# Transformer layers with FFN, compressed and selected attention, and retention

A Trainium2 kernel in Tile, and a series of changes to it. Each change is traced through the code, then its result is given.

Weights stream from HBM through the four-part `raw` tile, are split into high and low float32r halves in the `wh`/`wl` buffers, and are multiplied on TensorE by `mm3`. `compress` runs 128 steps in eight pairs: `cx_split` prepares page rows two steps ahead, three PSUM banks accumulate each pair, and a `cpost` generator finishes it. Generators such as `cpost`, `x_scale`, `x_parts` and `sample` are interleaved with the main loop by a modelled clock in `tick` and `until`, so the clock fixes the order in which instructions are issued. SBUF is shared through one-buffer tags and through `x_rings`, which hand out rooms in turn, and background tasks take the banks `x0` to `x3` through `hold` and `drop`. Semaphores derived from tile accesses order the data, and a new tile in a slot waits until the previous tile's last access is done.

## The inputs

The reference program's inputs, by name, type and shape:

~~~text
x_prompt: float32 [1, 256, 2048]
x_sample: float32 [8, 8, 2048]
state_ret: float32 [1, 8, 4, 128, 256]
cache_nsa_kv: float32 [1, 160, 128, 4, 2, 128]
cache_win: float32 [1, 8, 512, 2, 2, 128]
page_table: int32 [8, 16]
ffn1_w_up: float32 [1, 2048, 11264]
ffn1_w_down: float32 [1, 5632, 2048]
ln1_g: float32 [1, 2048]
ln1_b: float32 [1, 2048]
w_in: float32 [1, 2048, 5656]
w_out: float32 [1, 2048, 2048]
ret_gn_g: float32 [1, 1024]
ret_gn_b: float32 [1, 1024]
cmp_pos_k: float32 [1, 32, 128]
cmp_w1_k: float32 [1, 32, 128, 256]
cmp_w2_k: float32 [1, 256, 128]
cmp_pos_v: float32 [1, 32, 128]
cmp_w1_v: float32 [1, 32, 128, 256]
cmp_w2_v: float32 [1, 256, 128]
ln2_g: float32 [1, 2048]
ln2_b: float32 [1, 2048]
ffn2_w_up: float32 [1, 2048, 11264]
ffn2_w_down: float32 [1, 5632, 2048]
ln3_g: float32 [1, 2048]
ln3_b: float32 [1, 2048]
~~~

## The kernel

This version passes the check below. Parts that the changes do not touch are left out, as marked.

~~~python
import math
import numpy as np
import concourse.bass as bass
import concourse.tile as tile
from concourse import mybir
F32 = mybir.dt.float32
F32R = mybir.dt.float32r
I32 = mybir.dt.int32
AF = mybir.ActivationFunctionType
ALU = mybir.AluOpType
AX = mybir.AxisListType
D = 2048
KT = 16
NT = 320
DFF = 5632
FT = 44
ALPHA = 2.0 ** 0.25
EPS = 1e-5
NEG = -1.0e30
SCALE = 128.0 ** -0.5
PAST = 2048
NTMP = 5
def pack_cols(w, groups):
    k = w.shape[0]
    out = []
    for g in groups:
        cols = np.concatenate([w[:, a:b] for a, b in g], axis=1)
        out.append(cols.reshape(k // 256, 2, 128, cols.shape[1]).transpose(0, 2, 1, 3))
    a = np.stack(out)
    return np.ascontiguousarray(a.reshape(-1, 128, 2 * a.shape[-1]))
def up_groups():
    return [[(s * 256, s * 256 + 256), (DFF + s * 256, DFF + s * 256 + 256)] for s in range(22)]
def vec_tiles(v):
    return v.reshape(-1, 128).T
# ... lines 35 to 72 left out
def log_gamma():
    return np.log1p(-np.exp2(np.float32(-5.0) - np.arange(4, dtype=np.float32)))
def state_decay():
    p, lg = np.arange(128)[:, None], log_gamma()[None, :]
    sds = np.where(p < 64, np.exp(lg * (7.0 - p % 8)), 0.0)
    return np.concatenate([np.exp(lg * (127.0 - p)), sds], axis=1).astype(np.float32)
def constants():
    f = np.float32
    pos = np.concatenate([np.arange(256), np.tile(PAST + np.arange(8), 8)]).astype(f)
# ... lines 82 to 109 left out
    sum4 = np.tile(np.eye(32), (4, 1))
    idx30 = np.tile(np.arange(30.0), (128, 1))
# ... lines 112 to 130 left out
    def cat(parts):
        return np.ascontiguousarray(np.concatenate([np.asarray(x).reshape(128, -1) for x in parts], axis=1).astype(f))
    return {"c1": cat(c1), "c2": cat(c2), "ident": np.eye(128, dtype=f)}
C1 = dict(ct=320, st=320, tri=128, cm=128, cs=128, wm=8, mn=16, cover=32, hm=24, sum4=32, selt=512, idx30=30, roff=4)
C2 = dict(dmt=512, dms=256, dec=544, own=8, selx=128)
LG = [math.log1p(-2.0 ** (-5.0 - h)) for h in range(4)]
class Builder:
    def __init__(self, nc, tc, I, O, sb, ps):
        self.nc, self.tc, self.I, self.O, self.sb, self.ps = nc, tc, I, O, sb, ps
        self.clock = 0.0
        self.kn_done = self.gates_done = self.pc_done = self.b_done = self.vn_done = False
        self.mixed = self.rv_all = self.win_done = self.slc_done = self.ln2_begun = False
        self.aside = self.rows_split = self.compressed = False
        self.a_count = self.b_groups = self.in_flight = self.posts = self.x_done = 0
        self.bg = []
        self.free, self.held = ["x0", "x1", "x2", "x3"], {}
        self.n = 0
    def t(self, shape, tag, dt=F32, bufs=1):
        self.n += 1
        return self.sb.tile(shape, dt, name=f"{tag}_{self.n}", tag=tag, bufs=bufs)
    def p(self, tag, bufs=1):
        self.n += 1
        return self.ps.tile([128, 512], F32, name=f"{tag}_{self.n}", tag=tag, bufs=bufs)
    def x_room(self, k, shape, dt=F32):
        self.n += 1
        return self.x_rings[k].tile(shape, dt, name=f"x{k}_{self.n}")
    def hold(self):
        while not self.free:
            yield lambda: bool(self.free)
        tag = self.free.pop(0)
        ps = self.p(tag)
        self.held[id(ps)] = tag, ps
        return ps
    def drop(self, ps):
        self.free.append(self.held.pop(id(ps))[0])
    def mm(self, out, lhsT, rhs, start, stop, us):
        self.nc.tensor.matmul(out, lhsT, rhs, start=start, stop=stop)
        self.clock += us
    def mm3(self, out, wh, wl, xh, xl, start, stop, us=0.136):
        mm = self.nc.tensor.matmul
        mm(out, wh, xh, start=start, stop=False)
        mm(out, wh, xl, start=False, stop=False)
        mm(out, wl, xh, start=False, stop=stop)
        self.clock += 3 * us
    def split(self, hi, lo, src):
        self.nc.scalar.activation(hi, src, AF.Copy)
        self.nc.vector.tensor_tensor(lo, src, hi.bitcast(F32), op=ALU.subtract)
    def spawn(self, gen, delay=0.0):
        self.bg.append([self.clock + delay, gen, None])
    def ready(self):
        return [a for a in self.bg if a[2] is None or a[2]()]
    def tick(self, limit=2):
        for task in self.ready():
            if task[0] <= self.clock and limit:
                self.step(task)
                limit -= 1
    def step(self, task):
        self.bg.remove(task)
        try:
            d = next(task[1])
        except StopIteration:
            return
        task[2] = d if callable(d) else None
        task[0] = self.clock + (0.0 if callable(d) else d)
        self.bg.append(task)
    def until(self, cond):
        while not cond():
            task = min(self.ready(), key=lambda a: a[0])
            self.clock = max(self.clock, task[0])
            self.step(task)
    def drain(self):
        self.until(lambda: not self.bg)
    def main(self, gen):
        for _ in gen:
            self.tick()
    def wstream(self, aps):
        self.wq, self.n_dma, self.n_split, self.n_used = aps, 0, 0, 0
        self.w_limit, self.ahead = 0, 2
        self.raws, self.halves = {}, {}
        self.raw = self.t([128, 4, 1024], "raw")
    def w_load(self):
        r = self.raw[:, self.n_dma % 4]
        self.nc.sync.dma_start(out=r, in_=self.wq[self.n_dma])
        self.raws[self.n_dma] = r
        self.n_dma += 1
    def w_feed(self):
        while True:
            if self.n_dma < min(self.w_limit, len(self.wq)) and self.n_dma - self.n_split < 4 \
                    and self.n_dma < self.n_used + self.ahead + 4:
                self.w_load()
            elif self.n_split < min(self.n_used + self.ahead, self.n_dma):
                self.w_split()
            else:
                break
# ... lines 225 to 232 left out
    def w_next(self):
        self.n_used += 1
        self.w_feed()
        assert self.n_used <= self.n_split, (self.n_used, self.n_split)
        return self.halves.pop(self.n_used - 1)
# ... lines 238 to 267 left out
    def x_split(self, q):
        for kt in (2 * q, 2 * q + 1):
            self.split(self.xh[kt], self.xl[kt], self.xraw[q][:, kt % 2])
    def start_pre(self, c):
        if c < 6:
            self.x_split(c + 2)
        elif c == 7:
            self.constants()
    def x_rhs(self, kt):
        return self.xh[kt], self.xl[kt]
    def g_slot(self, f):
        return (f // 6, f % 6) if f < 36 else (6 + (f - 36) // 4, (f - 36) % 4)
    def window_copy(self, s):
        if 2 <= s < 10:
            self.nc.sync.dma_start(out=self.O["wold"][s - 2], in_=self.I["cwin"][s - 2, 8:512])
# ... lines 283 to 299 left out
    def ffn_down(self, coef, hook=None):
# ... lines 301 to 314 left out
        for sw in range(4):
            def rhs(kt):
                i, r = self.g_slot(kt)
                return rg[sw, i][0][:, r], rg[sw, i][1][:, r]
            def pre(c):
                part(22 * sw + c + 2)
                if sw == 0 and c == 4:
                    self.act_table(AF.Sqrt)
                if hook and sw == 3:
                    hook(c)
            yield from self.sweep(FT, rhs, lambda j, ps: self.ln_evac(sw, j, ps), pre)
    def ln_begin(self, coef, banks, spawn=True):
        ln = self.t([128, 3, NT], "ln")
        self.acc_d, self.acc_q, self.shift = ln[:, 0], ln[:, 1], ln[:, 2]
# ... lines 329 to 356 left out
    def put_aside(self, m):
        if self.aside:
            self.nc.sync.dma_start(out=self.x_aside[:, m], in_=self.d[m])
# ... lines 360 to 378 left out
    def ln_shift(self):
# ... lines 380 to 390 left out
        for m in list(range(4, KT)) + list(range(4)):
            nc.vector.tensor_tensor(self.d[m], self.d[m], self.shift, op=ALU.subtract)
            if m == KT - 1:
                self.ln_shifted = True
# ... lines 395 to 398 left out
    def act_table(self, func):
        self.nc.scalar.activation(self.small()[:, 0:1], self.eps[:, 0:1], func)
    def ln_sum(self):
        i = self.ln_n
        for ps, src in zip(self.ln_sums, self.ln_last[i - 1] if i else (self.acc_d, self.acc_q)):
            self.mm(ps[:, :NT], self.ones, src, i == 0, i == 4, 0.54)
        self.ln_n += 1
    def ln_stats(self, eps, ahead=4):
        nc = self.nc
        p1, p2 = self.ln_sums
        while self.ln_n < 5:
            self.ln_sum()
        self.ln_last = []
        self.dl, self.rs = self.acc_d, self.acc_q
        self.free += self.ln_banks
        nc.scalar.activation(self.dl, p1[:, :NT], AF.Copy, scale=0.125)
        sq = self.t([128, NT], "t", bufs=NTMP)
        nc.scalar.activation(sq, p1[:, :NT], AF.Square, scale=0.125)
        var = self.t([128, NT], "t", bufs=NTMP)
        nc.vector.scalar_tensor_tensor(var, p2[:, :NT], 0.125, sq, op0=ALU.mult, op1=ALU.subtract)
        std = self.t([128, NT], "t", bufs=NTMP)
        nc.scalar.activation(std, var, AF.Sqrt, bias=self.eps[:, eps:eps + 1])
        for m in range(ahead):
            d = self.d[m]
            (nc.gpsimd if m else nc.vector).tensor_tensor(d, d, self.dl, op=ALU.subtract)
        self.ln_ahead = ahead
        nc.vector.reciprocal(self.rs, std)
    def ln_scale(self, m, shared=True):
        nc, d = self.nc, self.d[m]
        if m >= self.ln_ahead:
            nc.vector.tensor_tensor(d, d, self.dl, op=ALU.subtract)
        (nc.gpsimd if shared and m % 3 else nc.vector).tensor_tensor(d, d, self.rs, op=ALU.mult)
    def ln_affine(self, m, col, y):
        self.nc.scalar.activation(y, self.d[m], AF.Identity, bias=self.vecs[:, col + KT + m:col + KT + m + 1],
                                  scale=self.vecs[:, col + m:col + m + 1])
    def ln_tiles(self, col):
        y = {}
        for step in range(KT + 2):
            if step < KT:
                self.ln_scale(step)
            m = step - 1
            if 0 <= m < KT:
                y[m] = self.t([128, NT], "t", bufs=NTMP)
                self.ln_affine(m, col, y[m])
            m = step - 2
            if m >= 0:
                self.xl[m] = self.x_room(1, [128, NT], F32R)
                self.split(self.xh[m], self.xl[m], y.pop(m))
            yield 1.3
    def constants(self):
# ... lines 449 to 478 left out
    def chunks(self, name):
        a = self.I[name]
        return [a[i] for i in range(a.shape[0])]
    def pages(self, outs, name, b, j):
        a = b * 16 + j
        _, at = self.nc.values_load_multi_w_load_instructions(
            self.pts[0:1, a:a + len(outs)], engines=(mybir.EngineType.SP,), min_val=0, max_val=159,
            skip_runtime_bounds_check_because="a page table holds pages of the pool")
        for out, v in zip(outs, at):
            self.nc.sync.dma_start(out=out, in_=self.I[name][bass.ds(v, 1)].rearrange("o p f -> (o p) f"))
# ... lines 489 to 520 left out
    def cw_load(self, kind, i):
        r = self.chunk[:, 1024 * (i % 2):1024 * (i % 2) + 1024]
        self.nc.sync.dma_start(out=r, in_=self.I["cw1" + "kv"[kind]][i])
        return r
    def cw_split(self, i, r):
        if self.cw[i] is None:
            self.cw[i] = self.t([128, 2, 1024], f"G{i}", F32R)
        self.split(self.cw[i][:, 0], self.cw[i][:, 1], r)
    def cw_sum(self, out, r):
        a = r.rearrange("p (s h f) -> p s h f", s=2, h=2)
        self.nc.gpsimd.tensor_tensor(out.rearrange("p (s f) -> p s f", s=2), a[:, :, 0], a[:, :, 1], op=ALU.add)
    def sums_room(self, i):
        return self.sums[:, 512 * i:512 * i + 512] if i < 4 else self.work[:, 512 * (i % 2):512 * (i % 2) + 512]
    def cs_split(self, i, r):
        if i < 6 and self.cs[i] is None:
            t = self.t([128, 2, 512], ("wh0", "wl0", "wh1", "wl1", "wh2", "wl2")[i], F32R)
            self.cs[i] = (t[:, 0], t[:, 1])
        self.split(*self.cs[i], r)
    def cx_load(self, kb, first, last):
        odd, b = divmod(kb % 4, 2)
        for j in range(first, last, 4):
            outs = []
            for k in range(j, min(j + 4, last)):
                room = self.rooms[odd][b]
                room, k = (room[0], k) if len(room) == 1 else (room[k // 8], k % 8)
                outs.append(room[:, 256 * k:256 * k + 256])
            self.pages(outs, ("pkc", "pvc")[kb // 8], kb % 8, j)
    def cx_ring(self, n):
        return [self.rr[n % 3][:, 768 * k:768 * k + 768].rearrange("p (t c) -> p t c", t=3) for k in range(2)]
    def cx_split(self, n):
        pair, s = divmod(n, 16)
        hi, lo = self.cx_ring(n)
        both = self.t([128, NT], "t", bufs=NTMP)[:, 0:256]
        at, src = 0, []
        for room in self.rooms[pair % 2]:
            for x in room:
                x = x.rearrange("p (g r s c) -> p r g s c", r=2, s=16, c=8)[:, :, :, s]
                c = slice(at, at + 8 * x.shape[2])
                self.nc.gpsimd.tensor_tensor(both[:, c].rearrange("p (g c) -> p g c", c=8), x[:, 0], x[:, 1], op=ALU.add)
                src.append((x, c))
                at = c.stop
        for x, c in src:
            view = lambda t: t[:, 0:2, c].rearrange("p t (g c) -> p t g c", c=8)
            self.split(view(hi), view(lo), x)
        self.split(hi[:, 2], lo[:, 2], both)
    def compress(self):
        raw = {}
        for n in range(128):
            pair, s = divmod(n, 16)
            if n == 0:
                self.rr_rest()
            if n < 126:
                self.cx_split(n + 2)
                self.rows_split = n == 125
            p, k = divmod(n - 13, 16)
            if 0 <= p < 6 and k < 8:
                self.cx_load(2 * p + 4 + k // 4, 4 * (k % 4), 4 * (k % 4) + 4)
            if n == 2:
                self.cx_load(3, 8, 16)
            if n in (0, 1, 3, 5, 7, 9):
                i = n // 2 + 3 if n else 2
                room = self.sums_room(i)
                if i > 5:
                    self.cw_sum(room, self.chunk[:, 1024 * (i % 2):1024 * (i % 2) + 1024])
                self.cs_split(i, room)
            if n in (32, 40):
                raw[n // 8 - 4] = self.cw_load(1, n // 8 - 4)
            if s == 0:
                banks = {6: ("x0", "m0", "m3"), 7: ("x2", "x3", "x1")}
                acc = [self.p(t) for t in banks.get(pair, ("x2", "x3", "m1") if pair % 2 else ("x0", "x1", "m0"))]
                if pair == 7:
                    self.free = ["x0"]
            i, s2 = divmod(s, 2)
            hi, lo = self.cx_ring(n)
            for t in range(3):
                for f in range(2):
                    if t < 2:
                        o = (2 * s2 + 1 - t) * 256 + 128 * f
                        wh, wl = (self.cw[i][:, k, o:o + 128] for k in range(2))
                    else:
                        o = s2 * 256 + 128 * f
                        wh, wl = (self.cs[i][k][:, o:o + 128] for k in range(2))
                    self.mm3(acc[t][:, 256 * f:256 * f + 256], wh, wl, hi[:, t], lo[:, t], s == 0 and f == 0,
                             s == 15 and f == 1, 0.11)
                yield
            i, step = divmod(n - 49, 3)
            if 0 <= i < 8 and step == 0:
                r = raw.pop(i)
                self.cw_sum(self.vsum, r)
                self.cw_split(i, r)
                if i < 6:
                    raw[i + 2] = self.cw_load(1, i + 2)
            elif 0 <= i < 8 and step == 1:
                self.cs_split(i, self.vsum)
            if s == 15:
                self.posts += 1
                self.spawn(self.cpost(pair, acc), 0.3 if pair < 7 else 10.0)
            if n == 112:
                self.w_limit, self.ahead = len(self.wq), 0
                self.w_feed()
                self.x_back(0, 12)
            elif n == 117:
                self.spawn(self.x_scale())
            elif n in (118, 123):
                self.ahead += 1
                self.w_feed()
        self.compressed = True
    def x_back(self, first, last):
        for m in range(first, last, 2):
            d = self.x_room(0, [128, 2, NT])
            self.nc.sync.dma_start(out=d, in_=self.x_aside[:, m:m + 2])
            self.d[m:m + 2] = d[:, 0], d[:, 1]
    def gelu(self, hs, u, wait=0.0):
        nc = self.nc
        nc.vector.tensor_scalar(u, u, 0.044715, 1.0, op0=ALU.mult, op1=ALU.add)
        nc.vector.tensor_tensor(u, u, hs, op=ALU.mult)
        yield wait
        nc.scalar.activation(u, u, AF.Tanh, scale=math.sqrt(2.0 / math.pi))
        yield wait
        nc.vector.scalar_tensor_tensor(u, u, 1.0, hs, op0=ALU.add, op1=ALU.mult)
    def cpost(self, pair, acc):
        nc = self.nc
        kind, b = pair // 4, 2 * (pair % 4)
        work = self.work if pair < 7 else self.t([128, 1024], "r0")
        y, u = work[:, 0:512], work[:, 512:1024]
        w2 = self.cw2[kind]
        po = (yield from self.hold()) if pair == 7 else self.p("m2")
        rows = y.rearrange("p (m r v) -> p r m v", r=2, v=2)
        two = lambda a: a.rearrange("p (m v) -> p m v", v=2)
        for f in range(2):
            q, p, c = (a[:, 256 * f:256 * f + 256] for a in acc)
            nc.scalar.activation(u[:, 0:256], q, AF.Copy)
            yield 1.0
            nc.vector.tensor_tensor(rows[:, 1, 0:127], two(p[:, 0:254]), two(u[:, 2:256]), op=ALU.add)
            nc.scalar.activation(rows[:, 1, 127:128], two(p[:, 254:256]), AF.Copy)
            yield 0.6
            nc.vector.tensor_tensor(u[:, 0:256], p, u[:, 0:256], op=ALU.add)
            nc.vector.tensor_tensor(rows[:, 0], two(c), two(u[:, 0:256]), op=ALU.subtract)
            if pair == 7 and f:
                self.free += ["x2", "x3", "x1"]
            yield 1.5
            pc = self.posc[:, 2 * kind + f:2 * kind + f + 1]
            nc.scalar.activation(u, y, AF.Square, bias=pc)
            nc.scalar.activation(y, y, AF.Identity, bias=pc)
            yield 1.5
            yield from self.gelu(y, u, 1.5)
            yield 2.0
            if kind == 0:
                self.mm(po, w2[:, f], u, f == 0, f == 1, 0.86)
            else:
                for k in range(4):
                    g = u[:, 256 * (k // 2):256 * (k // 2) + 256].rearrange("p (n v) -> p n v", v=2)[:, :, k % 2]
                    self.mm(po[:, 128 * k:128 * k + 128], g, w2[:, f], f == 0 and k == 0, f == 1 and k == 3, 0.22)
        if kind == 0:
            nc.scalar.activation(y.rearrange("p (b v n) -> p b n v", b=2, v=2),
                                 po.rearrange("p (b n v) -> p b n v", b=2, v=2), AF.Copy, scale=0.5)
        else:
            nc.scalar.activation(y, po, AF.Copy, scale=0.5)
        if pair == 7:
            self.drop(po)
        nc.gpsimd.dma_start(out=self.c_aside[:, kind, 256 * b:256 * b + 512], in_=y)
        self.posts -= 1
        if pair == 7:
            self.kc, self.vc = (self.t([128, 8, 256], f"K{k}") for k in range(2))
            for k, t in enumerate((self.kc, self.vc)):
                nc.gpsimd.dma_start(out=t.rearrange("p b c -> p (b c)"), in_=self.c_aside[:, k])
            self.kc = self.kc.rearrange("p b (v n) -> p b v n", v=2)
    def rope(self, ps, dst, scale=None):
        nc = self.nc
        sw = self.t([128, NT], "t", bufs=NTMP)
        sc = 1.0 if scale is None else scale
        nc.scalar.activation(sw[0:64], ps[64:128], AF.Copy, scale=sc)
        nc.scalar.activation(sw[64:128], ps[0:64], AF.Copy, scale=sc)
        t1 = self.t([128, NT], "t", bufs=NTMP)
        nc.vector.scalar_tensor_tensor(t1, ps, sc, self.k_ct, op0=ALU.mult, op1=ALU.mult)
        nc.gpsimd.tensor_tensor(sw, sw, self.k_st, op=ALU.mult)
        nc.gpsimd.tensor_tensor(dst, t1, sw, op=ALU.add)
    def nsa_storage(self):
        self.Q = [self.t([128, 2048], "G0"), self.t([128, 2048], "G1")]
        self.kvt = self.t([128, 2048], "G2")
        self.vst = [self.kvt[:, 1280:1600], self.kvt[:, 1600:1920]]
        self.misc = self.t([128, 2048], "G3")
        self.vn = self.t([128, 2048], "G4")
        m = self.misc
        self.vwt = m[:, 0:640].rearrange("p (v t) -> p v t", v=2)
        self.sig = m[:, 640:960]
        self.qs = m[:, 960:1472].rearrange("p (b r) -> p b r", b=16)
        self.gnat = m[:, 1472:1520].rearrange("p (q h) -> p q h", q=2)
        self.grow = m[:, 1520:1532].rearrange("p (g r) -> p g r", g=4)
        self.oc = m[:, 1532:2044].rearrange("p (g d) -> p g d", g=4)
        v = self.vn
        self.vnat = v[:, 0:1024].rearrange("p (t c d) -> p t c d", t=2, c=4)
        self.vnew = v[:, 1024:1280].rearrange("p (v d) -> p v d", v=2)
        self.vcp = v[:, 1280:1408]
        self.bm = v[:, 1408:1536].rearrange("p (g n) -> p g n", g=4)
        self.nc.gpsimd.memset(self.vcp, 0.0)
        self.ptr = self.t([128, 2048], "G7")
    def q_of(self, h):
        return self.Q[h // 4][:, 320 * (h % 4):320 * (h % 4) + 320]
    def kcp(self, v):
        return self.Q[v][:, 1280:1312]
    def ks(self, v):
        return self.Q[v][:, 1312:1632]
    def kw(self, v):
        return self.Q[v][:, 1632:1952]
    def kv_out(self, i, src):
        self.nc.gpsimd.dma_start(out=self.O["kvo"][i], in_=src)
    def w_in_nsa(self):
        nc = self.nc
        def evac_q(kv):
            def f(j, ps):
                self.rope(ps, self.q_of(4 * kv + j))
                if j == 3:
                    src = self.Q[kv][:, 0:1280].rearrange("p (h t) -> p h t", h=4)[:, :, 256:320]
                    for b in range(8):
                        nc.gpsimd.tensor_copy(self.qs[:, 2 * b + kv].rearrange("p (h i) -> p h i", h=4),
                                              src[:, :, 8 * b:8 * b + 8])
            return f
        def evac_cmp(j, ps):
            o = 640 * (j // 2)
            for n, at in ((slice(0, 256), o + 256 * (j % 2)), (slice(256, 320), o + 512 + 64 * (j % 2))):
                dst = self.kvt[:, at:at + n.stop - n.start]
                if n.start == 0 and j < 2:
                    tmp = self.t([128, NT], "t", bufs=NTMP)
# ... lines 745 to 766 left out
        def pre(c):
            self.until(lambda: self.x_done >= min(KT, 2 * c + 4))
            if c == 5:
                self.spawn(self.value_rows())
# ... lines 771 to 796 left out
    def gate_rows(self):
# ... lines 798 to 803 left out
        nc.scalar.activation(self.gnat, pt[:, 0:256].rearrange("p (q c) -> p q c", q=2)[:, :, 104:128], AF.Copy)
        gs = self.t([128, NT], "t", bufs=NTMP)
        nc.gpsimd.memset(gs[:, 0:24], 0.0)
        nc.vector.tensor_copy(gs[:64, 0:24], pt[:64, 360:384])
# ... lines 808 to 810 left out
        for g in range(4):
            self.mm(po[:, 32 * g:32 * g + 24], self.k_selt[:, 128 * g:128 * g + 128], gs[:, 0:24], True, True, 0.43)
        tm = self.t([128, NT], "t", bufs=NTMP)
        hm = self.k_hm
        for g in range(4):
# ... lines 816 to 820 left out
    def v_natural(self):
        nc = self.nc
        yield lambda: self.a_count == 4
        src = self.vst + [self.vwt[:, 0], self.vwt[:, 1]]
        for tt in range(3):
            n = 128 if tt < 2 else 64
            pt = yield from self.hold()
            for c in range(4):
                nc.tensor.transpose(pt[:n, 128 * c:128 * c + 128], src[c][:, 128 * tt:128 * tt + n], self.ident)
            self.clock += 0.44
            if tt < 2:
                nc.scalar.activation(self.vnat[:, tt].rearrange("p c d -> p (c d)"), pt, AF.Copy)
# ... lines 833 to 835 left out
            self.drop(pt)
            yield 1.5
        self.vn_done = True
    def prompt_compress(self):
        nc = self.nc
        wk = self.vn[:, 1536:1920]
        stage = self.t([128, 2, 1024], "G6")
        def load(n):
            raw = stage[:, n % 2]
            nc.sync.dma_start(out=raw, in_=self.I["cw1" + "kv"[n // 8]][n % 8])
            return raw
        raws = [load(0), load(1)]
        yield 5.0
        for kind in range(2):
            ph = yield from self.hold()
            for i in range(8):
                raw = raws.pop(0)
                for s2 in range(2):
                    s = 2 * i + s2
                    for r in range(2):
                        j = (2 * s + r) % 4
                        o = (s2 * 2 + r) * 256
                        at = 640 * kind + 16 * r + s
                        self.mm(ph[32 * j:32 * j + 32, 0:256], self.kvt[:, at:at + 497:16],
                                raw[:, o:o + 256], s < 2, s >= 14, 0.127)
# ... lines 861 to 892 left out
    def small(self):
        return self.t([128, 8], "sc", bufs=16)
    def coltile(self, ps, c, lhs, rhs, start, stop, us):
        for j in range(4):
            self.mm(ps[32 * j:32 * j + 32, c], lhs(j), rhs(j // 2, j % 2), start, stop, us)
    def softmax(self, s, sc, gate, after=(0.0, 0.0)):
        nc = self.nc
        nc.vector.tensor_reduce(sc[:, 1:2], s, axis=AX.X, op=ALU.max, negate=True)
# ... lines 901 to 906 left out
    def kv_load(self, g, i):
        nc = self.nc
        if self.a_count == 4 and "K1" not in self.ring:
            self.ring[:0] = ["K1", "r1"]
        tl = self.t([128, 2048], self.ring[0])
        self.ring.append(self.ring.pop(0))
        self.kv_tags.append(self.ring[-1])
        if i == 0:
            tl = tl.rearrange("p (b v n) -> p b v n", b=2, v=2)
            for b in range(2):
                nc.sync.dma_start(out=tl[:, b].rearrange("p v n -> p (v n)"), in_=self.I["wkt"][2 * g + b])
        elif i == 5:
            tl = tl.rearrange("p (b t f) -> p b t f", b=2, t=4)
            for b in range(2):
                nc.sync.dma_start(out=tl[:, b], in_=self.I["cwin"][2 * g + b][:, 256:512].rearrange("(t p) f -> p t f", p=128))
        elif i < 5:
            tl = tl.rearrange("p (b t f) -> p b t f", b=2, t=4)
            for b in range(2):
                self.pages([tl[:, b, k] for k in range(4)], "pks", 2 * g + b, 4 * (i - 1))
        else:
            for b in range(2):
                nc.gpsimd.indirect_dma_start(
                    out=tl[:, 1024 * b:1024 * b + 1024], out_offset=None, in_=self.I["pvs"],
                    in_offset=bass.IndirectOffsetOnAxis(ap=self.vrow[:, 2 * g + b, i - 6:i - 5], axis=0))
            tl = tl.rearrange("p (b t f) -> p b t f", b=2, t=4)
        return tl
    def select(self):
# ... lines 934 to 939 left out
        for g in range(4):
# ... lines 941 to 988 left out
            yield 0.8
            self.a_count = g + 1
    def sample(self):
        nc = self.nc
        kvq = []
        order = [(g, i) for g in range(4) for i in range(10)]
        ptr = self.ptr
        self.ring, self.kv_tags = ["r2", "r3"], []
        self.kv_time = 0.0
        def feed():
            while len(kvq) < len(self.ring) - 1 and order:
                g, i = order.pop(0)
                self.kv_time = max(self.kv_time, self.clock + 2.5) + (5.0 if 0 < i < 5 else 3.2)
                kvq.append((self.kv_load(g, i), self.kv_time))
        def arrival():
            return max(0.0, kvq[0][1] - self.clock)
        def take():
            self.kv_tags.pop(0)
            return kvq.pop(0)[0]
        feed()
        n_pt = 0
        for g in range(4):
            yield lambda: self.a_count > g
            q = lambda j: self.qs[:, 4 * g + j]
            gs = slice(256 + 16 * g, 272 + 16 * g)
# ... lines 1014 to 1027 left out
            self.drop(px)
            def new_rows(keys, dst):
                pn = yield from self.hold()
                self.coltile(pn, slice(0, 16), q, lambda b, v: keys(v)[:, gs], True, True, 0.07)
                add(dst, pn[:, 0:16], SCALE, self.k_mn, op0=ALU.mult, op1=ALU.add)
                self.drop(pn)
            for c in range(4):
# ... lines 1035 to 1038 left out
                feed()
                if c == 1 and g:
                    yield from new_rows(self.kw, sw[:, 512:528])
                if c == 2 and g:
                    yield from self.softmax(sw[:, :528], scw, self.grow[:, g, 2:3], (0.8, 0.8))
                yield 0.7
# ... lines 1045 to 1056 left out
            def turn(c):
# ... lines 1058 to 1060 left out
                for k in range(n):
# ... lines 1062 to 1065 left out
                    nc.tensor.transpose(px[:, 128 * k:128 * k + 128], src, self.ident)
                self.clock += 0.11 * n
                pts[c] = ptr[:, 512 * n_pt:512 * n_pt + 512]
                n_pt = (n_pt + 1) % 3
# ... lines 1070 to 1074 left out
            def values(c, vt):
                n, pt = 1 if c == 5 else 4, pts.pop(c)
                at = 128 * ((c + 3) // 4)
                for k in range(n):
                    rhs = (lambda b, v: self.vnew[:, v]) if c == 5 else (lambda b, v: vt[:, b, k, 128 * v:128 * v + 128])
                    self.coltile(po, slice(at, at + 128), lambda j: pt[:, 128 * k + 32 * j:128 * k + 32 * j + 32],
                                 rhs, c in (0, 1, 5) and k == 0, c in (0, 4, 5) and k == n - 1, 0.081)
            yield from turn(0)
            yield 0.3
# ... lines 1084 to 1088 left out
            yield arrival()
            values(0, take())
            feed()
            yield 3.5
            yield from turn(1)
            yield 1.2
            for c in range(1, 5):
                yield from turn(c + 1)
                yield arrival()
                values(c, take())
                feed()
                if c < 4:
                    yield 1.2
            def last(g=g, po=po, o=o, scw=scw, scs=scs, values=values):
                yield lambda: self.vn_done
                yield 1.0
                values(5, None)
                yield 1.0
                add(o, po[:, 0:128], scw[:, 0:1], self.oc[:, g], op0=ALU.mult, op1=ALU.add)
                add(o, po[:, 128:256], scs[:, 0:1], o, op0=ALU.mult, op1=ALU.add)
                nc.vector.tensor_tensor(o, o, po[:, 256:384], op=ALU.add)
                yield 1.5
                self.drop(po)
                px = yield from self.hold()
                nc.tensor.transpose(px[:, :128], o, self.ident)
                self.clock += 0.11
                for v in range(2):
                    dst = self.Q[v][:, 0:1280].rearrange("p (h t) -> p h t", h=4)[:, :, 256 + 16 * g:272 + 16 * g]
                    nc.scalar.activation(dst.rearrange("p h (b i) -> p b h i", b=2),
                                         px[:, :128].rearrange("p (b h i) -> p b h i", b=2, h=8)[:, :, 4 * v:4 * v + 4], AF.Copy)
                self.drop(px)
                self.b_groups += 1
                self.b_done = self.b_groups == 4
            self.spawn(last())
    def w_in_ret(self):
        nc = self.nc
        kscale = 128.0 ** -0.5
        def evac_q(j, ps):
            if j == 0:
                self.until(lambda: self.a_count == 4)
                self.R1 = self.t([128, 6, NT], "K0")
                self.rq = [self.R1[:, h] for h in range(4)]
            self.rope(ps, self.rq[j])
        def evac_k(j, ps):
            if j == 0:
                self.until(lambda: self.vn_done)
                self.rk = [self.R1[:, 4], self.R1[:, 5], self.misc[:, 0:320], self.misc[:, 320:640]]
            self.rope(ps, self.rk[j], kscale)
        def evac_v(half):
            def f(j, ps):
                if half == 0 and j == 0:
                    self.until(lambda: "r1" not in self.kv_tags and self.pc_done)
                    self.R2 = self.t([128, 2048], "G2")
                    self.rv2 = self.R2[:, 640:1664]
                    nc.gpsimd.memset(self.rv2[64:128], 0.0)
                    self.R3 = self.t([128, 2, 1024], "r1")
                t = self.t([128, NT], "t", bufs=NTMP)
                nc.scalar.activation(t, ps, AF.Copy)
                self.spawn(self.rv_natural(4 * half + j, t), 1.0)
            return f
        def evac_g(half):
            def f(j, ps):
                self.until(lambda: self.b_done if half else self.vn_done)
                nc.scalar.activation(self.gate_of(4 * half + j), ps, AF.Silu)
            return f
# ... lines 1154 to 1163 left out
        def pre(c):
            if c:
                next(residual)
                next(residual)
# ... lines 1168 to 1171 left out
    def gate_of(self, i):
        if i < 4:
            return (self.R2[:, 0:320], self.R2[:, 320:640], self.R2[:, 1664:1984], self.misc[:, 640:960])[i]
        return self.ptr[:, 320 * i - 1280:320 * i - 960]
# ... lines 1176 to 1303 left out
    def state_load(self, h, tag):
        tl = self.t([128, 8, 256], tag)
        self.nc.sync.dma_start(out=tl, in_=self.I["st"][h])
        return tl
# ... lines 1308 to 1380 left out
    def group_norm(self, h, o, slot):
# ... lines 1382 to 1412 left out
        for e in range(2):
            i = 2 * h + e
            yield 0.8
            yield lambda: self.d[8 + i] is not None
            self.mh[i], self.ml[i] = self.xh[i], self.xh[8 + i]
            self.split(self.mh[i], self.ml[i], o[:, e])
        self.norm_busy[slot] = False
        self.n_ret -= 1
# ... lines 1421 to 1434 left out
                    self.mm(pb[:, 256 * u:256 * u + 256], self.km[b // 4][:, b % 4 + u, 128 * h:128 * h + 128],
                            self.rv2[:, 256 * h:256 * h + 256], True, True, 0.43)
                two = sin[:, b:b + 2].rearrange("p b e -> p (b e)")
                nc.vector.scalar_tensor_tensor(two, two, math.exp(8.0 * LG[h]), pb, op0=ALU.mult, op1=ALU.add)
                self.drop(pb)
                yield 1.5
            nc.sync.dma_start(out=self.O["rss"][h], in_=sin)
    def ln1_task(self):
        yield 3.0
        self.ln_stats(1, 0)
        self.act_table(AF.Tanh)
    def x_scale(self):
        self.x_scaled = 0
        self.spawn(self.x_parts(), 2.0)
        for m in range(KT):
            if m == 10:
                yield lambda: self.posts == self.compressed
                self.x_back(12, KT)
            self.ln_scale(m)
            self.x_scaled = m + 1
            yield 1.0
    def x_parts(self):
        y = {}
        for m in range(KT + 1):
            if m < KT:
                yield lambda: self.x_scaled > m and (self.compressed if m > 11 else self.rows_split)
                y[m] = self.t([128, NT], "t", bufs=NTMP)
                self.ln_affine(m, 0, y[m])
            if m:
                self.xh[m - 1], self.xl[m - 1] = (self.x_room(k, [128, NT], F32R) for k in range(2))
                self.split(self.xh[m - 1], self.xl[m - 1], y.pop(m - 1))
                self.x_done = m
            yield 1.0
    def down1_hook(self, c):
        splits = {2: 0, 5: 1, 8: 2, 11: 3, 14: 4, 17: 5, 18: 6, 20: 7}
        loads = {0: 0, 1: 1, 3: 2, 6: 3, 9: 4, 12: 5, 15: 6, 17: 7}
        if c in splits:
            i = splits[c]
            r = self.chunk[:, 1024 * (i % 2):1024 * (i % 2) + 1024]
            self.cw_split(i, r)
            if i < 6:
                self.cw_sum(self.sums_room(i), r)
        if c in loads:
            self.cw_load(0, loads[c])
        if c == 0:
            self.rooms = [[[self.x_room(0, [128, 4096])], [self.raw.rearrange("p k f -> p (k f)")]], None]
            self.work = self.x_room(0, [128, 1024])
        if 8 <= c < 16:
            self.cx_load(0, 2 * c - 16, 2 * c - 14)
        if 16 <= c < 20:
            self.cx_load(1, 4 * c - 64, 4 * c - 60)
        if c == 21:
            self.rr = [self.t([128, 2080], t, F32R) for t in ("r0", "r2")]
            self.cs = [None] * 8
            self.first_splits(0)
    def first_splits(self, i):
        self.cx_split(i)
        self.cs_split(i, self.sums_room(i))
    def rr_rest(self):
        self.first_splits(1)
        self.rr.append(self.t([128, 2080], "r1", F32R))
        d = self.t([128, 2080], "r3")
        self.rooms[1] = [[self.x_room(1, [128, 4096])], [d[:, 0:2048], self.sums]]
        last = self.x_room(1, [128, 512], F32R)
        self.vsum = self.x_room(1, [128, 512])
        tails = [t[:, 1536:2048] for t in self.rr]
        self.cs[6:8] = (tails[0], tails[1]), (tails[2], last)
        self.cx_load(3, 0, 8)
        self.cx_load(2, 0, 16)
    def all(self, upto=None):
        nc = self.nc
        names = ("wup1", "wdn1", "win_nsa", "win_gate", "win_ret", "wout", "wup2", "wdn2")
# ... lines 1507 to 1513 left out
        self.cw = [None] * 8
        self.sums, self.chunk = (self.t([128, 2048], f"K{i}") for i in range(2))
        self.spawn(self.positions())
        self.aside = True
        self.x_aside = nc.dram_tensor("x_aside", (128, KT, NT), F32, kind="Internal").ap()
        self.c_aside = nc.dram_tensor("c_aside", (128, 2, 2048), F32, kind="Internal").ap()
        self.main(self.ffn_down(2 * ALPHA, self.down1_hook))
        self.aside = False
        self.spawn(self.ln1_task())
        self.main(self.compress())
        self.nsa_storage()
# ... lines 1525 to 1528 left out
        self.ln_stats(0)
        tiles = self.ln_tiles(32)
        for _ in range(4):
            next(tiles)
        self.ln2_begun = True
        self.drain()
        def pre(c):
            for _ in range(3):
                next(tiles, None)
        self.main(self.ffn_up(pre))
        self.main(self.ffn_down(2 * ALPHA))
# ... lines 1540 to 1553 left out
        def evac(sw):
            def f(j, ps):
                m = 4 * sw + j
                self.nc.vector.tensor_tensor(self.d[m], self.d[m], ps, op=ALU.add)
            return f
# ... lines 1559 to 1564 left out
def outputs():
    return {"y": (128, KT, NT), "rsp": (128, 4, 256), "rss": (4, 128, 8, 256), "kvo": (12, 128, NT), "wold": (8, 504, 512)}
# ... lines 1567 to 1578 left out
def build(nc, tc, I, O, upto=None):
    with tc.tile_pool(name="sb", bufs=1) as sb, \
            tc.tile_pool(name="ps", bufs=1, space=bass.MemoryType.PSUM) as ps, tc.manual_schedule():
        Builder(nc, tc, I, O, sb, ps).all(upto)
def kernel(**inputs):
# ... lines 1584 to 1587 left out
    I = {k: nc.dram_tensor(k, a.shape, mybir.dt.from_np(a.dtype), kind="ExternalInput").ap() for k, a in arrays.items()}
    O = {k: nc.dram_tensor(k, s, F32, kind="ExternalOutput").ap() for k, s in outputs().items()}
# ... lines 1590 to 1593 left out
~~~

## The check

Each version is built for the chip and then run in the instruction-level simulator with its race detector on. The run must end, and the outputs must be finite and agree with the reference within bounds. A version can fail by a data race (a PSUM bank conflict among them), a semaphore race, a deadlock, NaN or inf, wrong values, a read of memory that it has not written, or a refusal by the build. The simulator fills memory that was never written with NaN and refuses most reads of bytes that still belong to an earlier tile. Tile gives a tile its slot at its first write; tiles of one tag take their slots in the order in which the code first writes them, while other ready work may be reordered; a deadlock over slots is found when the kernel is built.

## Change 1, to the kernel above

This one passes the check and is taken as given; a later change starts from it.

~~~diff
--- before.py
+++ after.py
@@ -141,7 +141,7 @@
         self.kn_done = self.gates_done = self.pc_done = self.b_done = self.vn_done = False
         self.mixed = self.rv_all = self.win_done = self.slc_done = self.ln2_begun = False
         self.aside = self.rows_split = self.compressed = False
-        self.a_count = self.b_groups = self.in_flight = self.posts = self.x_done = 0
+        self.a_count = self.b_groups = self.in_flight = self.posts = self.x_done = self.x_normal = self.x_came = 0
         self.bg = []
         self.free, self.held = ["x0", "x1", "x2", "x3"], {}
         self.n = 0
@@ -426,7 +426,7 @@
     def ln_scale(self, m, shared=True):
         nc, d = self.nc, self.d[m]
         if m >= self.ln_ahead:
-            nc.vector.tensor_tensor(d, d, self.dl, op=ALU.subtract)
+            (nc.gpsimd if shared and m % 3 == 9 else nc.vector).tensor_tensor(d, d, self.dl, op=ALU.subtract)
         (nc.gpsimd if shared and m % 3 else nc.vector).tensor_tensor(d, d, self.rs, op=ALU.mult)
     def ln_affine(self, m, col, y):
         self.nc.scalar.activation(y, self.d[m], AF.Identity, bias=self.vecs[:, col + KT + m:col + KT + m + 1],
@@ -618,16 +618,17 @@
             if n == 112:
                 self.w_limit, self.ahead = len(self.wq), 0
                 self.w_feed()
-                self.x_back(0, 12)
+                self.x_back(range(0, 12, 2))
+                self.x_back([14], self.chunk[:, 0:640].rearrange("p (k t) -> p k t", k=2))
             elif n == 117:
                 self.spawn(self.x_scale())
             elif n in (118, 123):
                 self.ahead += 1
                 self.w_feed()
         self.compressed = True
-    def x_back(self, first, last):
-        for m in range(first, last, 2):
-            d = self.x_room(0, [128, 2, NT])
+    def x_back(self, tiles, room=None):
+        for m in tiles:
+            d = self.x_room(0, [128, 2, NT]) if room is None else room
             self.nc.sync.dma_start(out=d, in_=self.x_aside[:, m:m + 2])
             self.d[m:m + 2] = d[:, 0], d[:, 1]
     def gelu(self, hs, u, wait=0.0):
@@ -664,7 +665,7 @@
             nc.scalar.activation(y, y, AF.Identity, bias=pc)
             yield 1.5
             yield from self.gelu(y, u, 1.5)
-            yield 2.0
+            yield 2.5
             if kind == 0:
                 self.mm(po, w2[:, f], u, f == 0, f == 1, 0.86)
             else:
@@ -691,10 +692,9 @@
         sc = 1.0 if scale is None else scale
         nc.scalar.activation(sw[0:64], ps[64:128], AF.Copy, scale=sc)
         nc.scalar.activation(sw[64:128], ps[0:64], AF.Copy, scale=sc)
-        t1 = self.t([128, NT], "t", bufs=NTMP)
-        nc.vector.scalar_tensor_tensor(t1, ps, sc, self.k_ct, op0=ALU.mult, op1=ALU.mult)
+        nc.vector.scalar_tensor_tensor(dst, ps, sc, self.k_ct, op0=ALU.mult, op1=ALU.mult)
         nc.gpsimd.tensor_tensor(sw, sw, self.k_st, op=ALU.mult)
-        nc.gpsimd.tensor_tensor(dst, t1, sw, op=ALU.add)
+        nc.gpsimd.tensor_tensor(dst, dst, sw, op=ALU.add)
     def nsa_storage(self):
         self.Q = [self.t([128, 2048], "G0"), self.t([128, 2048], "G1")]
         self.kvt = self.t([128, 2048], "G2")
@@ -845,7 +845,7 @@
             nc.sync.dma_start(out=raw, in_=self.I["cw1" + "kv"[n // 8]][n % 8])
             return raw
         raws = [load(0), load(1)]
-        yield 5.0
+        yield 7.0
         for kind in range(2):
             ph = yield from self.hold()
             for i in range(8):
@@ -1098,7 +1098,7 @@
                 values(c, take())
                 feed()
                 if c < 4:
-                    yield 1.2
+                    yield 1.8
             def last(g=g, po=po, o=o, scw=scw, scs=scs, values=values):
                 yield lambda: self.vn_done
                 yield 1.0
@@ -1444,27 +1444,25 @@
         self.ln_stats(1, 0)
         self.act_table(AF.Tanh)
     def x_scale(self):
-        self.x_scaled = 0
         self.spawn(self.x_parts(), 2.0)
-        for m in range(KT):
-            if m == 10:
+        for step in range(KT + 2):
+            if step == 10:
                 yield lambda: self.posts == self.compressed
-                self.x_back(12, KT)
-            self.ln_scale(m)
-            self.x_scaled = m + 1
+                self.x_back([12])
+                self.x_came = True
+            if step < KT:
+                self.ln_scale(step)
+            if step > 1:
+                self.ln_affine(step - 2, 0, self.d[step - 2])
+                self.x_normal = step - 1
             yield 1.0
     def x_parts(self):
-        y = {}
-        for m in range(KT + 1):
-            if m < KT:
-                yield lambda: self.x_scaled > m and (self.compressed if m > 11 else self.rows_split)
-                y[m] = self.t([128, NT], "t", bufs=NTMP)
-                self.ln_affine(m, 0, y[m])
-            if m:
-                self.xh[m - 1], self.xl[m - 1] = (self.x_room(k, [128, NT], F32R) for k in range(2))
-                self.split(self.xh[m - 1], self.xl[m - 1], y.pop(m - 1))
-                self.x_done = m
-            yield 1.0
+        for m in range(KT):
+            yield lambda: self.x_normal > m and self.x_came and (self.compressed if m > 11 else self.rows_split)
+            self.xh[m], self.xl[m] = (self.x_room(k, [128, NT], F32R) for k in range(2))
+            self.split(self.xh[m], self.xl[m], self.d[m])
+            self.x_done = m + 1
+            yield 0.5
     def down1_hook(self, c):
         splits = {2: 0, 5: 1, 8: 2, 11: 3, 14: 4, 17: 5, 18: 6, 20: 7}
         loads = {0: 0, 1: 1, 3: 2, 6: 3, 9: 4, 12: 5, 15: 6, 17: 7}
~~~

## Change 2, on top of change 1

This one passes the check and is taken as given; some later changes start from it.

~~~diff
--- before.py
+++ after.py
@@ -998,7 +998,7 @@
         def feed():
             while len(kvq) < len(self.ring) - 1 and order:
                 g, i = order.pop(0)
-                self.kv_time = max(self.kv_time, self.clock + 2.5) + (5.0 if 0 < i < 5 else 3.2)
+                self.kv_time = max(self.kv_time, self.clock + 2.5) + (4.5 if 0 < i < 5 else 3.0)
                 kvq.append((self.kv_load(g, i), self.kv_time))
         def arrival():
             return max(0.0, kvq[0][1] - self.clock)
~~~

## Change 3, on top of change 2

~~~diff
--- before.py
+++ after.py
@@ -665,7 +665,7 @@
             nc.scalar.activation(y, y, AF.Identity, bias=pc)
             yield 1.5
             yield from self.gelu(y, u, 1.5)
-            yield 2.5
+            yield 2.0
             if kind == 0:
                 self.mm(po, w2[:, f], u, f == 0, f == 1, 0.86)
             else:
~~~

The change shortens the wait in `cpost` between `gelu` and the matmuls into `po` from 2.5 to 2.0. Two things are to be checked: whether the matmuls that read `u` remain ordered behind the last write of `gelu` whatever the wait, and whether the `K1` tile of `cpost` for pair 7 is still first written after the last use of `d[14]` and `d[15]` in `self.chunk`.

`gelu` ends with `nc.vector.scalar_tensor_tensor(u, u, 1.0, hs, ...)`, issued before the shortened `yield`. The matmuls that take `u`, whole for `kind` 0 and through `g` for `kind` 1, are issued after it and read the same tile, so TensorE waits on VectorE's semaphore. The next round's `activation` into `u` is issued after those matmuls and waits for them in turn. The number in the `yield` only decides which other tasks issue work in between.

Pair 7's `cpost` starts 10.0 after `n == 127`. A round now waits 1.0 + 0.6 + 4 × 1.5 + 2.0 = 9.6, so the first write of `vc` in `K1` comes at least 29.2 after that point. Pair 6's post, begun at `n == 111`, is over by the end of `n == 127`, and `x_came` follows once `posts == compressed`. `x_scale` then has at most eight waits of 1.0 left and `x_parts` sixteen of 0.5, 16.0 together. `tick` steps only tasks whose time has come and `until` the earliest one, so the splits of `d[14]` and `d[15]` are issued well before `vc` is written.

Verdict: it passes the check.

Result: the version passed the check.

## Change 4, to the kernel above

~~~diff
--- before.py
+++ after.py
@@ -141,7 +141,7 @@
         self.kn_done = self.gates_done = self.pc_done = self.b_done = self.vn_done = False
         self.mixed = self.rv_all = self.win_done = self.slc_done = self.ln2_begun = False
         self.aside = self.rows_split = self.compressed = False
-        self.a_count = self.b_groups = self.in_flight = self.posts = self.x_done = 0
+        self.a_count = self.b_groups = self.in_flight = self.posts = self.x_done = self.x_there = 0
         self.bg = []
         self.free, self.held = ["x0", "x1", "x2", "x3"], {}
         self.n = 0
@@ -573,7 +573,7 @@
                 self.cx_split(n + 2)
                 self.rows_split = n == 125
             p, k = divmod(n - 13, 16)
-            if 0 <= p < 6 and k < 8:
+            if p < 6 and 0 <= k < 8:
                 self.cx_load(2 * p + 4 + k // 4, 4 * (k % 4), 4 * (k % 4) + 4)
             if n == 2:
                 self.cx_load(3, 8, 16)
@@ -586,10 +586,10 @@
             if n in (32, 40):
                 raw[n // 8 - 4] = self.cw_load(1, n // 8 - 4)
             if s == 0:
-                banks = {6: ("x0", "m0", "m3"), 7: ("x2", "x3", "x1")}
-                acc = [self.p(t) for t in banks.get(pair, ("x2", "x3", "m1") if pair % 2 else ("x0", "x1", "m0"))]
+                banks = ("x2", "x3", "x0" if pair == 7 else "m1") if pair % 2 else ("x0", "x1", "m0")
+                acc = [self.p(t) for t in banks]
                 if pair == 7:
-                    self.free = ["x0"]
+                    self.free = ["x1"]
             i, s2 = divmod(s, 2)
             hi, lo = self.cx_ring(n)
             for t in range(3):
@@ -619,17 +619,20 @@
                 self.w_limit, self.ahead = len(self.wq), 0
                 self.w_feed()
                 self.x_back(0, 12)
-            elif n == 117:
-                self.spawn(self.x_scale())
+                self.spawn(self.x_scale(), 6.0)
             elif n in (118, 123):
                 self.ahead += 1
                 self.w_feed()
+            elif n == 122:
+                self.until(lambda: not self.posts)
+                self.x_back(12, KT)
         self.compressed = True
     def x_back(self, first, last):
         for m in range(first, last, 2):
             d = self.x_room(0, [128, 2, NT])
             self.nc.sync.dma_start(out=d, in_=self.x_aside[:, m:m + 2])
             self.d[m:m + 2] = d[:, 0], d[:, 1]
+        self.x_there = last
     def gelu(self, hs, u, wait=0.0):
         nc = self.nc
         nc.vector.tensor_scalar(u, u, 0.044715, 1.0, op0=ALU.mult, op1=ALU.add)
@@ -657,14 +660,14 @@
             nc.vector.tensor_tensor(u[:, 0:256], p, u[:, 0:256], op=ALU.add)
             nc.vector.tensor_tensor(rows[:, 0], two(c), two(u[:, 0:256]), op=ALU.subtract)
             if pair == 7 and f:
-                self.free += ["x2", "x3", "x1"]
+                self.free += ["x2", "x3", "x0"]
             yield 1.5
             pc = self.posc[:, 2 * kind + f:2 * kind + f + 1]
             nc.scalar.activation(u, y, AF.Square, bias=pc)
             nc.scalar.activation(y, y, AF.Identity, bias=pc)
             yield 1.5
             yield from self.gelu(y, u, 1.5)
-            yield 2.0
+            yield 3.0
             if kind == 0:
                 self.mm(po, w2[:, f], u, f == 0, f == 1, 0.86)
             else:
@@ -1447,9 +1450,7 @@
         self.x_scaled = 0
         self.spawn(self.x_parts(), 2.0)
         for m in range(KT):
-            if m == 10:
-                yield lambda: self.posts == self.compressed
-                self.x_back(12, KT)
+            yield lambda: self.x_there > m
             self.ln_scale(m)
             self.x_scaled = m + 1
             yield 1.0
@@ -1486,12 +1487,10 @@
         if c == 21:
             self.rr = [self.t([128, 2080], t, F32R) for t in ("r0", "r2")]
             self.cs = [None] * 8
-            self.first_splits(0)
-    def first_splits(self, i):
-        self.cx_split(i)
-        self.cs_split(i, self.sums_room(i))
+            for i in range(2):
+                self.cx_split(i)
+                self.cs_split(i, self.sums_room(i))
     def rr_rest(self):
-        self.first_splits(1)
         self.rr.append(self.t([128, 2080], "r1", F32R))
         d = self.t([128, 2080], "r3")
         self.rooms[1] = [[self.x_room(1, [128, 4096])], [d[:, 0:2048], self.sums]]
~~~

The change moves the second first split into `down1_hook`, widens the `cx_load` condition, reassigns the PSUM banks of pairs 6 and 7, and makes `x_scale` wait on `x_there`. Two things are to be checked: whether `r2` and `wl0` have no later reader of their old tiles at `c == 21`, and whether pair 6's `cpost` can release `x0` without PE work queued behind pair 7's first write there.

At `c == 21` only `kt` 42 and 43 remain, both in slot 7 of `g_slot`. `wh0` was already rewritten at this point, and `mm3` reads `wh` and `wl` of a chunk together; `r1` and `r3` are still left to `rr_rest`. Whatever the writes to `r2` and `wl0` wait for is FFN work that precedes `compress`, so they take no part in what follows.

Pair 6 accumulates in `x0`, `x1`, `m0`, and its `cpost` is spawned after `n == 111`. Pair 7's third bank is now also `x0`, with one slot, and its first matmul is issued at `n == 112`, `t == 2`. By then `cpost` has read only the first half of `q`.

The slot is freed after round `f == 1` runs `nc.scalar.activation(u[:, 0:256], q, AF.Copy)`. That write to `u` must follow round 0's matmuls into `po`, which read all of `u` through `g`. They are issued some six steps later, behind pair 7's matmul on TensorE, and matmuls start in program order (the Trainium skill, TensorE: Matmul & The Clock Gate). Pair 7 waits for `cpost`, `cpost` for its matmuls, and these for pair 7.

Verdict: it deadlocks.

Result: the version deadlocked.

~~~text
DeadlockException: Deadlock detected!
Tile x0_1023_13018 (needed by I-13033, InstMatmult from kernel.py::171) is waiting for a slot of tag 'x0' of pool 'ps' (bufs=1); all of that tag's slots are held by x0_1001_12487.
If the tiles on a line above must be live at the same time, raise bufs= for their tag or give some of them another tag.
  line 1589, in kernel: with tile.TileContext(nc) as tc:
~~~

## Change 5, on top of change 2

~~~diff
--- before.py
+++ after.py
@@ -623,7 +623,7 @@
             elif n == 117:
                 self.spawn(self.x_scale())
             elif n in (118, 123):
-                self.ahead += 1
+                self.ahead += 2
                 self.w_feed()
         self.compressed = True
     def x_back(self, tiles, room=None):
@@ -845,7 +845,7 @@
             nc.sync.dma_start(out=raw, in_=self.I["cw1" + "kv"[n // 8]][n % 8])
             return raw
         raws = [load(0), load(1)]
-        yield 7.0
+        yield 5.0
         for kind in range(2):
             ph = yield from self.hold()
             for i in range(8):
~~~

The change raises `ahead` by two rather than one at `n` of 118 and 123, and shortens the first wait of `prompt_compress` to 5.0. Two things are to be checked: whether each `wh`/`wl` buffer that `w_split` writes has no later reader through `self.cs` or an unconsumed entry of `halves`, and whether the earlier `hold()` in `prompt_compress` leaves no circular wait over banks.

`cs_split` names the weight buffers: `wh0`, `wl0` to `wh2`, `wl2`, three pairs with one slot each. `compress` reads `wh0` through `self.cs[0]` last at `n == 113`, so old readers do not hold it. At `n == 112` `ahead` is 0 and `w_feed` only loads raw chunks, four beyond `n_used`. It becomes 2 at `n == 118` and 4 at `n == 123`, and `w_split` runs while `n_split < n_used + ahead`. `compress` never calls `w_next`, so four unconsumed entries need three buffer pairs, and the fourth split returns to `wh0`.

Its ScalarE write waits for the first entry's matmuls, which belong to the `w_in_nsa` sweep after `compress`. Before them TensorE must do `n == 126`, whose `hi` rows come from `cx_split(126)`, called at `n == 124`. Those activations stand behind the fourth split on ScalarE. ScalarE waits for TensorE and TensorE for ScalarE.

The earlier `hold()` in `prompt_compress` yields until `self.free` has a bank, so it issues nothing that blocks and adds no wait to this circle.

Verdict: it deadlocks.

Result: the version deadlocked.

~~~text
DeadlockException: Deadlock detected!
Tile wh0_1048_13389 (needed by I-13391, InstActivation from kernel.py::176) is waiting for a slot of tag 'wh0' of pool 'sb' (bufs=1); all of that tag's slots are held by wh0_1037_13190.
If the tiles on a line above must be live at the same time, raise bufs= for their tag or give some of them another tag.
  line 1588, in kernel: with tile.TileContext(nc) as tc:
~~~
